# Hybrid layer: attention and gated short convolution, output projection, RMS normalization

A Trainium2 kernel in Tile, and a series of changes to it. Each change is traced through the code, then its result is given.

The kernel runs 20 passes of matrix products: 16 over `w` for the eight projections and four over `wout`. Each pass walks 16 quads of the contraction in the order `ORDERS[p]`; a quad in `SEVENS[p]` uses seven products built from sums of blocks, and every other quad uses eight plain products. Operands `A[q]` stay in SBUF as high and low float32r halves, while weights stream through three-slot rings `raw`, `hi` and `lo`, split by ScalarE and VectorE two units ahead of the matmuls. Attention, convolution and most of the residual, square and gain steps of the final normalization are queued as tasks between matmul blocks; those that need PSUM use banks 1, 5, 6 and 7 while no seven-product quad fills them. Tile dependencies supply the semaphores, but which operand a block reads is fixed by the Python dictionary `A` when the block is traced.

## The reference

~~~python
import math
import jax
import jax.numpy as jnp
from jax import lax
import numpy as np
D_MODEL = 4096
BATCH = 1
SEQ = 256
DEPTH = 1
MIX_W = D_MODEL
HEAD_DIM = 128
ATTN_W = MIX_W // 2
CONV_W = MIX_W - ATTN_W
N_ATTN_HEADS = ATTN_W // HEAD_DIM
N_CONV_GROUPS = CONV_W // HEAD_DIM
BLOCK = 256
TOPK = 3
QCHUNK = 32
CONV_WIDTH = 3
NUM_BUCKETS = 32
MAX_DISTANCE = 128
EPS = 1e-6
PROJ_W = 4 * ATTN_W + 4 * CONV_W
kernel_name = "hymba_moba_shortconv_t5bias"
def rmsnorm(x, g):
    xf = x.astype(jnp.float32)
    y = xf * lax.rsqrt(jnp.mean(xf * xf, axis=-1, keepdims=True) + EPS)
    return (y * g.astype(jnp.float32)).astype(x.dtype)
def rel_bucket(dist):
    n = jnp.maximum(dist, 0)
    max_exact = NUM_BUCKETS // 2
    nf = jnp.maximum(n, 1).astype(jnp.float32)
    large = max_exact + (jnp.log(nf / max_exact) / math.log(MAX_DISTANCE / max_exact)
                         * (NUM_BUCKETS - max_exact)).astype(jnp.int32)
    large = jnp.minimum(large, NUM_BUCKETS - 1)
    return jnp.where(n < max_exact, n, large)
def moba_attention(q, k, v, rel_bias):
    B, S, H, Dh = q.shape
    nb = -(-S // BLOCK)
    s_pad = nb * BLOCK
    pad = ((0, 0), (0, s_pad - S), (0, 0), (0, 0))
    kp = jnp.pad(k, pad)
    vp = jnp.pad(v, pad)
    kb = kp.reshape(B, nb, BLOCK, H, Dh)
    vb = vp.reshape(B, nb, BLOCK, H, Dh)
    kmean = jnp.mean(kb.astype(jnp.float32), axis=2)
    pos = jnp.arange(S)
    qblk = pos // BLOCK
    gate = jnp.einsum('bshd,bnhd->bhsn', q.astype(jnp.float32), kmean)
    past = jnp.arange(nb)[None, :] < qblk[:, None]
    gate = jnp.where(past[None, None], gate, -jnp.inf)
    k_eff = min(TOPK, nb)
    _, sel = lax.top_k(gate, k_eff)
    valid = jnp.arange(k_eff)[None, :] < qblk[:, None]
    kbh = kb.transpose(0, 3, 1, 2, 4)
    vbh = vb.transpose(0, 3, 1, 2, 4)
    bias_tab = rel_bias.T.astype(jnp.float32)
    b_i = jnp.arange(B)[:, None, None, None]
    h_i = jnp.arange(H)[None, :, None, None]
    kin = jnp.arange(BLOCK)
    scale = Dh ** -0.5
    def chunk(c):
        start = c * QCHUNK
        qpos = start + jnp.arange(QCHUNK)
        q_c = lax.dynamic_slice_in_dim(q, start, QCHUNK, 1)
        sel_c = lax.dynamic_slice_in_dim(sel, start, QCHUNK, 2)
        val_c = lax.dynamic_slice_in_dim(valid, start, QCHUNK, 0)
        k_sel = kbh[b_i, h_i, sel_c]
        v_sel = vbh[b_i, h_i, sel_c]
        kpos = sel_c[..., None] * BLOCK + kin
        dist = qpos[None, None, :, None, None] - kpos
        bias_s = bias_tab[h_i[..., None], rel_bucket(dist)]
        l_sel = jnp.einsum('bqhd,bhqnkd->bhqnk', q_c, k_sel).astype(jnp.float32) * scale + bias_s
        l_sel = jnp.where(val_c[None, None, :, :, None], l_sel, -jnp.inf)
        own = start // BLOCK
        k_own = lax.dynamic_slice_in_dim(kp, own * BLOCK, BLOCK, 1)
        v_own = lax.dynamic_slice_in_dim(vp, own * BLOCK, BLOCK, 1)
        dist_o = qpos[:, None] - (own * BLOCK + kin)[None, :]
        bias_o = bias_tab[:, rel_bucket(dist_o)]
        l_own = jnp.einsum('bqhd,bkhd->bhqk', q_c, k_own).astype(jnp.float32) * scale + bias_o[None]
        l_own = jnp.where((dist_o >= 0)[None, None], l_own, -jnp.inf)
        logits = jnp.concatenate([l_sel.reshape(B, H, QCHUNK, k_eff * BLOCK), l_own], axis=-1)
        p = jax.nn.softmax(logits, axis=-1).astype(v.dtype)
        p_sel = p[..., :k_eff * BLOCK].reshape(B, H, QCHUNK, k_eff, BLOCK)
        p_own = p[..., k_eff * BLOCK:]
        return (jnp.einsum('bhqnk,bhqnkd->bqhd', p_sel, v_sel)
                + jnp.einsum('bhqk,bkhd->bqhd', p_own, v_own))
    out = lax.map(chunk, jnp.arange(S // QCHUNK))
    return jnp.moveaxis(out, 0, 1).reshape(B, S, H, Dh)
def short_conv(u, w):
    S = u.shape[1]
    up = jnp.pad(u, ((0, 0), (CONV_WIDTH - 1, 0), (0, 0)))
    y = up[:, 0:S] * w[0]
    for j in range(1, CONV_WIDTH):
        y = y + up[:, j:j + S] * w[j]
    return y
def setup_inputs(seed: int = 0) -> dict:
    key = jax.random.key(seed)
    ks = jax.random.split(key, 8)
    x = jax.random.normal(ks[0], (BATCH, SEQ, D_MODEL), jnp.float32)
    norm_gain = 1.0 + 0.02 * jax.random.normal(ks[1], (DEPTH, D_MODEL), jnp.float32)
    w_in = jax.random.normal(ks[2], (DEPTH, D_MODEL, PROJ_W), jnp.float32) * D_MODEL ** -0.5
    conv_w = jax.random.normal(ks[3], (DEPTH, CONV_WIDTH, CONV_W), jnp.float32) * CONV_WIDTH ** -0.5
    w_out = jax.random.normal(ks[4], (DEPTH, ATTN_W + CONV_W, D_MODEL), jnp.float32) * (ATTN_W + CONV_W) ** -0.5
    rel_bias = 0.5 * jax.random.normal(ks[5], (NUM_BUCKETS, N_ATTN_HEADS), jnp.float32)
    final_gain = 1.0 + 0.02 * jax.random.normal(ks[6], (D_MODEL,), jnp.float32)
    return {"x": x, "norm_gain": norm_gain, "w_in": w_in, "conv_w": conv_w,
            "w_out": w_out, "rel_bias": rel_bias, "final_gain": final_gain}
def reference(x, norm_gain, w_in, conv_w, w_out, rel_bias, final_gain):
    B, S, _ = x.shape
    split_at = [ATTN_W, 2 * ATTN_W, 3 * ATTN_W, 4 * ATTN_W,
                4 * ATTN_W + CONV_W, 4 * ATTN_W + 2 * CONV_W, 4 * ATTN_W + 3 * CONV_W]
    h = x
    for l in range(DEPTH):
        u = rmsnorm(h, norm_gain[l])
        proj = jnp.einsum('bsd,df->bsf', u, w_in[l])
        q, k, v, z_a, hc, b_gate, c_gate, z_c = jnp.split(proj, split_at, axis=-1)
        q = q.reshape(B, S, N_ATTN_HEADS, HEAD_DIM)
        k = k.reshape(B, S, N_ATTN_HEADS, HEAD_DIM)
        v = v.reshape(B, S, N_ATTN_HEADS, HEAD_DIM)
        attn = moba_attention(q, k, v, rel_bias).reshape(B, S, ATTN_W) * jax.nn.silu(z_a)
        conv = b_gate * short_conv(c_gate * hc, conv_w[l]) * jax.nn.silu(z_c)
        mixed = jnp.concatenate([attn, conv], axis=-1)
        h = h + jnp.einsum('bsf,fd->bsd', mixed, w_out[l])
    return rmsnorm(h, final_gain)
_drawn_inputs = setup_inputs
def setup_inputs(seed=0):
    import zlib
    import numpy as np
    out = dict(_drawn_inputs(seed))
    spreads = {}
    factors = {'norm_gain': 3.477, 'final_gain': 7.926, 'rel_bias': 5.913}
    for name, (base, spread) in spreads.items():
        noise = np.random.default_rng([zlib.crc32(name.encode()), seed]).standard_normal(out[name].shape)
        drawn = base * np.exp(spread * noise) if base else spread * noise
        out[name] = jnp.asarray(drawn.astype(out[name].dtype))
    for name, factor in factors.items():
        out[name] = (out[name] * factor).astype(out[name].dtype)
    return out
~~~

## The kernel

This version passes the check below.

~~~python
from contextlib import ExitStack
import numpy as np
import concourse.bass as bass
import concourse.tile as tile
from concourse import mybir
from concourse._compat import with_exitstack
from concourse.masks import make_identity
F32 = mybir.dt.float32
F32R = mybir.dt.float32r
BF16 = mybir.dt.bfloat16
AF = mybir.ActivationFunctionType
ALU = mybir.AluOpType
AX = mybir.AxisListType
P = 128
S = 256
D = 4096
KT = D // P
NQ = KT // 2
H = 16
HG = 4
NDP = 4
EPS = 1e-6
SCALE = 128 ** -0.5
MASKED = -1e30
B = 512
QUAD = 4 * B
WARM = 10
PRE_FROM = 2
T1S = 8
T1_LEAD = 3
COPY = 32
T1_AT = 26
AHEAD = 2
PATS = {"7": "PSPSPSPSPSPSPSPP", "8": "PSPSSPSPSSPSPSPP", "n": "PSPSPSPSSPSPSPSP",
        "9": "PSPSSPSSPSSPSSPP", "m": "PSPSSPSPSSPSPSSP", "e": "PSPSPSPSPSPSSPPP", "f": "PSPSSPSPSSPSSPPP",
        "t": "PSSPSSSPSSPSSSPP"}
KIND = "01tttttt" "ttt9t9t9" "099e"
RING = 3
SLOT = 4
LO = 4
HI = 2
OUT_AT = (12, 18, 20, 26, 30, 40)
TS = (5, 7, 9, 11)
AHEAD_HI = 8
LEAD = 2
KEPT = 13
BUCKETS = 32
COPIES = 32
EDGES = [16, 19, 21, 24, 27, 31, 35, 40, 46, 52, 59, 67, 77, 87, 99, 113]
SEVEN = (0, 2, 4, 6, 8, 10, 12, 14, 11, 9)
EIGHT = (1, 3, 5, 7, 9, 13, 15)
FIRST0 = (1, 3, 5, 7, 0, 9, 2, 8, 4, 10, 6, 12, 11, 14, 13, 15)
FIRST = (1, 3, 5, 7, 0, 9, 8, 2, 6, 4, 10, 11, 12, 13, 14, 15)
SECOND = (0, 11, 2, 4, 1, 6, 3, 8, 5, 10, 7, 12, 9, 14, 13, 15)
SWAP = {1: 2, 2: 1, 3: 5, 5: 3, 4: 6, 6: 4, 7: 8, 8: 7}
N_PAIRS = 16
PAIRS = [x for g in range(4) for x in (((0, 1), g), ((2, 3), g))]
PAIRS += [x for g in range(4) for x in (((4, 6), g), ((7, 5), g))]
def in_order(pattern, seven, eight):
    a, b = iter(seven), iter(eight)
    return tuple(next(a) if x == "S" else next(b) for x in pattern)
def of(pattern):
    seven = SEVEN[:pattern.count("S")]
    eight = dict.fromkeys(EIGHT + SEVEN[len(seven):])
    return in_order(pattern, seven, [q for q in eight if q not in seven]), set(seven)
ORDERS, SEVENS = zip(*([(FIRST0, {8, 10, 12, 14}), (SECOND, {4, 6, 8, 10, 12, 14})]
                       + [of(PATS[k]) for k in KIND[2:N_PAIRS]]
                       + [(FIRST, {8, 6, 10, 12, 14})] + [of(PATS[k]) for k in KIND[N_PAIRS + 1:]]))
BOTH = {q for q in range(NQ) for p in range(N_PAIRS)
        if q in SEVENS[p] and any(q not in SEVENS[x] for x in range(p, N_PAIRS))}
LAST = N_PAIRS + NDP - 1
BACK = dict(zip(((LAST, 2), (LAST, 6)), (q for q in ORDERS[LAST] if q in SEVENS[LAST - 1] - SEVENS[LAST] - BOTH)))
assert set(BACK.values()) | BOTH >= {q for p in range(N_PAIRS, LAST) for q in SEVENS[p] - SEVENS[LAST]}
assert all(q in SEVENS[x] for q in BACK.values() for x in range(N_PAIRS + 1, LAST))
SIZES = [8 if q in BOTH else 7 if any(q in x for x in SEVENS) else 4 for q in range(NQ)]
QUADS = [(p, i, q) for p, order in enumerate(ORDERS) for i, q in enumerate(order)]
PRE = [n for n, (p, i, q) in enumerate(QUADS) if q in SEVENS[p] and p >= PRE_FROM]
RAISE = {(1, 1): 4, (1, 3): 6, (1, 6): 0, (1, 8): 2, (1, 10): 11, (1, 12): 9,
         (N_PAIRS, 6): 0, (N_PAIRS, 8): 2, (N_PAIRS, 10): 4, (N_PAIRS, 12): 11}
M_AT = {(15, 3): 1, (15, 5): 3, (15, 7): 5, (15, 8): 7, (15, 9): 0, (15, 10): 8, (15, 11): 9,
        (15, 13): 2, (15, 14): 6, (15, 15): 4, (16, 0): 10, (16, 2): 11, (16, 3): 12, (16, 5): 13,
        (16, 7): 14, (16, 9): 15}
@with_exitstack
def hymba_layer(ctx: ExitStack, tc: tile.TileContext, xT, xres, gain, w, convw, wout,
                relb, onehot, fgain, out):
    nc = tc.nc
    PSUM = bass.MemoryType.PSUM
    ps_ = ctx.enter_context(tc.tile_pool(name="ps", bufs=1, space=PSUM))
    dram = ctx.enter_context(tc.tile_pool(name="dram", bufs=1, space=bass.MemoryType.DRAM))
    const = ctx.enter_context(tc.tile_pool(name="const", bufs=1, side="left"))
    g_sb = const.tile([P, KT], F32, name="g_sb")
    ident = const.tile([P, P], F32, name="ident")
    make_identity(nc, ident)
    rT = const.tile([P, 2], F32, name="rT")
    rQ = const.tile([P, 2], F32, name="rQ")
    cw = const.tile([P, 16, 3], F32, name="cw")
    sx = const.tile([P, 2, NDP], F32, name="sx")
    ss = const.tile([P, 2, NDP + 1], F32, name="ss")
    const.tile([P, 8], F32, name="pad")
    bias_d = dram.tile([H, COPIES, 384], F32, name="bias_d")
    m_d = dram.tile([NQ, P, 4 * P], F32, name="m_d")
    kt = ctx.enter_context(tc.tile_pool(name="kt", bufs=1, side="left"))
    wp = ctx.enter_context(tc.tile_pool(name="wp", bufs=1, side="left"))
    ep = ctx.enter_context(tc.tile_pool(name="ep", bufs=1, side="left"))
    right = ExitStack()
    pool = right.enter_context(tc.tile_pool(name="attn", bufs=1, side="right"))
    cur = {"pool": pool, "p": 0}
    def bank(n):
        return ps_.tile([P, 512], F32, name=f"p{SWAP[n] if cur['p'] % 2 else n}")
    zero = pool.tile([P, 512], BF16, name="zero", tag="qk", bufs=2)
    nc.vector.memset(zero, 0.0)
    warm = bank(1)
    for _ in range(WARM):
        nc.tensor.matmul(warm, zero[:, :P], zero, start=True, stop=True)
    spare = const.tile([P, 2], F32, name="spare")
    nc.scalar.copy(spare, zero[:, :2])
    A = {}
    def g_at(q):
        return 7 if q in BOTH else 0
    def operands(q):
        A[q] = kt.tile([P, SIZES[q], 2, P], F32R, name=f"k{q}")
        return A[q]
    def sums_of(q, c):
        for dst, a, b, op in ((4, 0, 2, ALU.add), (5, 4, 1, ALU.subtract),
                              (6, 3, 5, ALU.subtract), (g_at(q), 0, 1, ALU.subtract)):
            nc.vector.tensor_tensor(c[:, dst], c[:, a], c[:, b], op)
    def parts(dst, c):
        nc.scalar.copy(dst[:, :, 0], c)
        nc.vector.tensor_tensor(dst[:, :, 1], c, dst[:, :, 0].bitcast(F32), ALU.subtract)
    def x_tile(i):
        if i % 2 == 0:
            cur["xr"] = pool.tile([P, 2, 2, S], F32, name="xr", tag="qk"[i // 2 % 2])
        return cur["xr"][:, i % 2]
    def x_load(i, q):
        xr = x_tile(i)
        nc.sync.dma_start(xr, xT[q].rearrange("p (k t) -> p k t", k=2))
        return xr
    def x_again(q):
        c = ep.tile([P, 8, P], F32, name="c", bufs=2)
        nc.sync.dma_start(c[:, :4], xT[q].rearrange("p (a b) -> p a b", a=4))
        return c
    def scale_again(q, c):
        for j in range(2):
            x = c[:, 2 * j:2 * j + 2]
            nc.scalar.activation(x, x, AF.Copy, scale=g_sb[:, 2 * q + j:2 * q + j + 1])
        return c
    def x_scaled(q, xr):
        c = ep.tile([P, 8, P], F32, name="c", bufs=2)
        for j in range(2):
            nc.scalar.activation(c[:, 2 * j:2 * j + 2], xr[:, j].rearrange("p (a b) -> p a b", a=2),
                                 AF.Copy, scale=g_sb[:, 2 * q + j:2 * q + j + 1])
        return c
    def x_parts(q, xr):
        dst = operands(q)
        if q in SEVENS[0]:
            c = x_scaled(q, xr)
            sums_of(q, c)
            parts(dst, c[:, :SIZES[q]])
            return
        for j in range(2):
            d, xk = dst[:, 2 * j:2 * j + 2], xr[:, j].rearrange("p (a b) -> p a b", a=2)
            g = g_sb[:, 2 * q + j:2 * q + j + 1]
            nc.scalar.activation(d[:, :, 0], xk, AF.Copy, scale=g)
            nc.vector.scalar_tensor_tensor(d[:, :, 1], xk, g, d[:, :, 0].bitcast(F32),
                                           op0=ALU.mult, op1=ALU.subtract)
    def m_load(q):
        c = ep.tile([P, 8, P], F32, name="c", bufs=2)
        nc.sync.dma_start(c[:, :4], m_d[q].rearrange("p (a b) -> p a b", a=4))
        return c
    def m_parts(q, c):
        dst = operands(q)
        if q in SEVENS[N_PAIRS]:
            sums_of(q, c)
            parts(dst, c[:, :SIZES[q]])
        else:
            parts(dst[:, :4], c[:, :4])
    def made_up(q, c):
        sums_of(q, c)
        parts(A[q][:, 4:7], c[:, 4:7])
        parts(A[q][:, g_at(q):g_at(q) + 1], c[:, g_at(q):g_at(q) + 1])
    def squares(n):
        p, t = divmod(n, 2)
        if n == 0:
            cur["xq"] = ep.tile([P, 4, B], F32, name="es")
        xq = cur["xq"][:, 2 * t:2 * t + 2].rearrange("p n c -> p (n c)")
        nc.sync.dma_start(xq, xres[p][:, t * 2 * B:(t + 1) * 2 * B])
        nc.scalar.activation(xq, xq, AF.Square, accum_out=sx[:, t, p:p + 1])
    def rsqrt(dst, v, n):
        s = const.tile([P, n], F32, name="rs_s", tag=f"rs_s{n}")
        nc.scalar.activation(s, v, AF.Sqrt)
        nc.vector.reciprocal(dst, s)
        for i in range(n):
            nc.vector.scalar_tensor_tensor(s[:, i:i + 1], dst[:, i:i + 1], v[:, i:i + 1], s[:, i:i + 1],
                                           op0=ALU.mult, op1=ALU.add)
        nc.vector.reciprocal(dst, s)
    def token_scale():
        s2 = const.tile([P, 2], F32, name="s2x")
        nc.vector.tensor_reduce(s2, sx, axis=AX.X, op=ALU.add)
        nc.vector.tensor_scalar(s2, s2, 0.25 / D, 0.25 * EPS, op0=ALU.mult, op1=ALU.add)
        rsqrt(rT, s2, 2)
        nc.vector.tensor_scalar(rQ, rT, SCALE, None, op0=ALU.mult)
    def r_(t):
        return rT[:, t:t + 1]
    def bias_rows():
        tab = pool.tile([BUCKETS + 1, H], F32, name="tab", tag="pt", bufs=4)
        nc.vector.memset(tab, MASKED)
        nc.sync.dma_start(tab[:BUCKETS], relb)
        oh = pool.tile([BUCKETS + 1, 384], F32, name="oh", tag="pt", bufs=4)
        nc.sync.dma_start(oh, onehot)
        ps = bank(5)
        nc.tensor.matmul(ps[:H, :384], tab, oh, start=True, stop=True)
        row = pool.tile([H, 384], F32, name="row", tag="pt", bufs=4)
        nc.vector.tensor_copy(row, ps[:H, :384])
        return row
    def bias_store(row):
        nc.sync.dma_start(bias_d, row[:, None, :].to_broadcast([H, COPIES, 384]))
    V, Z, Q, K, QK, SM, PT, AM, BT, MT = [{} for _ in range(10)]
    def bias_load(g, n):
        if n == 0:
            BT[g] = pool.tile([P, HG, 384], F32, name="bt")
        a, (c0, c1, at) = n // 2 * COPIES, ((0, S, P - 1), (S, 384, S - 1))[n % 2]
        nc.sync.dma_start(BT[g][a:a + COPIES, :, c0:c1],
                          bass.AP(tensor=bias_d.tensor,
                                  offset=bias_d.offset + g * HG * COPIES * 384 + at - a,
                                  ap=[[383, COPIES], [COPIES * 384, HG], [1, c1 - c0]]))
    def turn(h, n):
        g, c = h // HG, (h % HG) * P
        ps = bank(n)
        for i, src in enumerate((Q, K)):
            for t in range(2):
                nc.tensor.transpose(ps[:, i * S + t * P:i * S + (t + 1) * P], src[g][:, t, c:c + P], ident)
        QK[h] = pool.tile([P, 512], F32, name="qk", bufs=2)
        nc.scalar.copy(QK[h], ps)
    def scores(h, n):
        qk, lg = QK.pop(h), BT[h // HG][:, h % HG]
        ps = bank(n)
        nc.tensor.matmul(ps[:, :S], qk[:, P:S], qk[:, S:], start=True, stop=True)
        nc.tensor.matmul(ps[:, S:384], qk[:, :P], qk[:, S:384], start=True, stop=True)
        nc.vector.tensor_tensor(lg, ps[:, :384], lg, ALU.add)
        st = pool.tile([P, 6], F32, name="st", bufs=5)
        for i, (a, b) in enumerate(((0, S), (S, 384))):
            nc.vector.tensor_reduce(st[:, i:i + 1], lg[:, a:b], axis=AX.X, op=ALU.max, negate=True)
            nc.scalar.activation(lg[:, a:b], lg[:, a:b], AF.Exp, bias=st[:, i:i + 1],
                                 accum_out=st[:, 2 + i:3 + i])
        SM[h] = lg, st
    def probs(h, n):
        ps = bank(n)
        lg, st = SM[h]
        nc.vector.reciprocal(st[:, 4:6], st[:, 2:4])
        for j in range(3):
            nc.tensor.transpose(ps[:, j * P:(j + 1) * P], lg[:, j * P:(j + 1) * P], ident)
        PT[h] = pool.tile([P, 384], F32, name="pt", bufs=4)
        nc.scalar.copy(PT[h], ps[:, :384])
    def values(h, n):
        g, c = h // HG, (h % HG) * P
        v, pt = V[g][:, :, c:c + P], PT.pop(h)
        st = SM.pop(h)[1]
        ps = bank(n)
        nc.tensor.matmul(ps[:, :P], pt[:, S:], v[:, 0], start=True, stop=True)
        nc.tensor.matmul(ps[:, P:S], pt[:, :P], v[:, 0], start=True, stop=False)
        nc.tensor.matmul(ps[:, P:S], pt[:, P:S], v[:, 1], start=False, stop=True)
        AM[h] = pool.tile([P, 2, P], F32, name="am", bufs=2)
        for t in range(2):
            nc.vector.scalar_tensor_tensor(AM[h][:, t], ps[:, t * P:(t + 1) * P], st[:, 5 - t:6 - t],
                                           Z[g][:, t, c:c + P], op0=ALU.mult, op1=ALU.mult)
    def m_tile(k):
        if k % 2 == 0:
            if k < H:
                t = ep.tile([P, 8, P], F32, name="c", bufs=2)[:, :4].rearrange("p (k a) c -> p k (a c)", k=2)
            else:
                t = cur["pool"].tile([P, 2, S], F32, name="mt", bufs=2)
            MT[k // 2] = t
        return MT[k // 2][:, k % 2]
    def m_store(k):
        if k % 2:
            nc.sync.dma_start(m_d[k // 2], MT.pop(k // 2).rearrange("p k t -> p (k t)"))
    def mixed(h, n):
        am = AM.pop(h)
        ps = bank(n)
        for t in range(2):
            nc.tensor.transpose(ps[:, t * P:(t + 1) * P], am[:, t], ident)
        nc.scalar.copy(m_tile(h), ps[:, :S])
        m_store(h)
    cv = {}
    right2 = ExitStack()
    def open_conv():
        right.close()
        cur["pool"] = right2.enter_context(tc.tile_pool(name="conv", bufs=1, side="right"))
        nc.sync.dma_start(cw, convw)
    def conv(k, n):
        j = (k % 4) * P
        s, b = cv["s"][:, :, j:j + P], cv["b"][:, :, j:j + P]
        ps = bank(n)
        for t in range(2):
            nc.tensor.transpose(ps[:, t * P:(t + 1) * P], s[:, t], ident)
        for t in range(2):
            nc.tensor.transpose(ps[:, S + t * P:S + (t + 1) * P], b[:, t], ident)
        y = cur["pool"].tile([P, S], F32, name="y", bufs=4)
        nc.scalar.activation(y, ps[:, :S], AF.Copy, scale=cw[:, k, 2:3])
        for i in (1, 2):
            nc.vector.scalar_tensor_tensor(y[:, i:], ps[:, :S - i], cw[:, k, 2 - i:3 - i], y[:, i:],
                                           op0=ALU.mult, op1=ALU.add)
        nc.vector.tensor_tensor(m_tile(16 + k), ps[:, S:], y, ALU.mult)
        m_store(16 + k)
    ENDS = ((3, 1, 1), (2, 1, 0), (4, 0, 0), (8, 0, 1))
    def early(acc):
        es = cur["es"] = ep.tile([P, 4, B], F32, name="es")
        nc.scalar.copy(es[:, 0], acc[1])
        nc.vector.tensor_tensor(es[:, 1], acc[6], es[:, 0], ALU.add)
        nc.vector.tensor_tensor(es[:, 2], acc[7], es[:, 1], ALU.add)
        nc.vector.tensor_tensor(es[:, 1::2], acc[5][:, None, :].to_broadcast([P, 2, B]), es[:, 1:3], ALU.subtract)
    def part(t, n):
        return cur["es"][:, 2 * (1 - t) + n]
    def scaled(e, r):
        nc.scalar.activation(e, e, AF.Copy, scale=r)
    def two_done(dsts, rows):
        for b_, t, n in ENDS:
            nc.vector.scalar_tensor_tensor(dsts[n][:, t], cur["acc"][b_], rows[n][:, t:t + 1], part(t, n),
                                           op0=ALU.mult, op1=ALU.add)
    def qk_end(g):
        Q[g], K[g] = (pool.tile([P, 2, B], F32, name=x) for x in "qk")
        two_done((Q[g], K[g]), (rQ, rT))
    def vz_end(g):
        V[g], Z[g] = (pool.tile([P, 2, B], F32, name=x, tag=y) for x, y in ("vq", "zk"))
        two_done((V[g], Z[g]), (rT, rT))
        nc.scalar.activation(Z[g], Z[g], AF.Silu)
    def hc_end(g):
        if g == 0:
            open_conv()
        h, s = cur["pool"].tile([P, 2, B], F32, name="ch", tag="hz"), cur["pool"].tile([P, 2, B], F32, name="s")
        cv["s"] = s
        two_done((h, s), (rT, rT))
        nc.vector.tensor_tensor(s, s, h, ALU.mult)
    def zb_end(g):
        z, b = cur["pool"].tile([P, 2, B], F32, name="cz", tag="hz"), cur["pool"].tile([P, 2, B], F32, name="b")
        cv["b"] = b
        two_done((z, b), (rT, rT))
        nc.scalar.activation(z, z, AF.Silu)
        nc.vector.tensor_tensor(b, b, z, ALU.mult)
    fin = {}
    def open_out():
        right2.close()
        fin["pool"] = ctx.enter_context(tc.tile_pool(name="fin", bufs=1, side="right"))
        fin["hg"] = fin["pool"].tile([P, 2, D], F32, name="hg")
        out_load(0)
    def out_load(p):
        nc.sync.dma_start(fin["hg"][:, :, 2 * p * B:2 * (p + 1) * B], xres[p].rearrange("p (t f) -> p t f", t=2))
    def gain_load(p):
        gf = fin["gf"] = ep.tile([P, 8, P], F32, name="c", bufs=2).rearrange("p n c -> p (n c)")
        nc.sync.dma_start(gf, bass.AP(tensor=fgain.tensor, offset=fgain.offset + p * 2 * B,
                                      ap=[[0, P], [1, 2 * B]]))
    def row_of(p, t):
        return fin["hg"][:, t, 2 * p * B:2 * (p + 1) * B]
    def pair_of(t):
        return cur["es"][:, 2 * (1 - t):2 * (2 - t)].rearrange("p n c -> p (n c)")
    def out_early(p, acc):
        early(acc)
        if p == NDP - 1:
            for t in (0, 1):
                added(p, t)
        gain_load(p)
    def out_end(p):
        for b_, t, n in ENDS:
            nc.vector.tensor_tensor(part(t, n), cur["acc"][b_], part(t, n), ALU.add)
    def added(p, t):
        nc.vector.tensor_tensor(row_of(p, t), row_of(p, t), pair_of(t), ALU.add)
    def squared(p, t):
        nc.scalar.activation(pair_of(t), row_of(p, t), AF.Square, accum_out=ss[:, t, p:p + 1])
    def gained(p, t):
        nc.vector.tensor_tensor(row_of(p, t), row_of(p, t), fin["gf"], ALU.mult)
    def last_end(t, acc_):
        n = acc_ in (3, 8)
        row = row_of(NDP - 1, t)[:, n * B:(n + 1) * B]
        nc.vector.tensor_tensor(row, cur["acc"][acc_], row, ALU.add)
        at = NDP - (acc_ in (3, 4))
        nc.scalar.activation(part(t, n), row, AF.Square, accum_out=ss[:, t, at:at + 1])
    def summed(t):
        s2 = fin["s", t] = const.tile([P, 2], F32, name="s2", bufs=2)
        nc.vector.tensor_reduce(s2[:, 1:], ss[:, t, :NDP], axis=AX.X, op=ALU.add)
        nc.vector.tensor_scalar(s2[:, 1:], s2[:, 1:], 0.25 / D, 0.25 * EPS, op0=ALU.mult, op1=ALU.add)
    def finish(t):
        s2, at = fin["s", t], NDP
        nc.vector.tensor_scalar(s2[:, :1], ss[:, t, at:at + 1], 0.25 / D, s2[:, 1:], op0=ALU.mult, op1=ALU.add)
        rf = const.tile([P, 1], F32, name="rf", bufs=2)
        rsqrt(rf, s2[:, :1], 1)
        for n, (a, b) in enumerate(((0, 512), (512, 1024), (1024, 2048), (2048, 3072), (3072, 4096))):
            row = fin["hg"][:, t, a:b]
            if n == 2:
                nc.scalar.activation(row, row, AF.Copy, scale=rf)
            elif n == 4:
                nc.vector.scalar_tensor_tensor(row, row, rf, fin["gf"], op0=ALU.mult, op1=ALU.mult)
            else:
                nc.vector.tensor_scalar(row, row, rf, None, op0=ALU.mult)
            nc.sync.dma_start(out[t * P:(t + 1) * P, a:b], row)
    quads = QUADS
    raws, xrs, halves, sums, kept_at = {}, {}, {}, {}, []
    t1_d = [dram.tile([COPY, P * B // COPY], F32, name=f"t1_{j}") for j in range(T1S)]
    t1s, t1_next = {}, [0]
    def source(n):
        return w[n] if n < w.shape[0] else wout[n - w.shape[0]]
    def parted(n):
        flat = source(n).rearrange("p c -> (p c)")
        return flat[:P * B].rearrange("(a c) -> a c", a=COPY), flat[P * B:].rearrange("(p c) -> p c", p=P)
    def by_rows(t1):
        return t1.rearrange("a (r c) -> (a r) c", c=B)
    def first_sum(n):
        t1 = t1s[n] = t1_d[PRE.index(n) % T1S]
        b12, rest = parted(n)
        nc.sync.dma_start(t1, b12)
        nc.gpsimd.dma_start(by_rows(t1), rest[:, :B], accum_op=ALU.add)
    def load(n):
        if n >= len(quads):
            return
        p, i, q = quads[n]
        raw = raws[n] = wp.tile([P, QUAD], F32, name="raw", bufs=AHEAD + 1)
        src = source(n)
        if p == 0:
            if i == 0:
                nc.scalar.dma_start(g_sb, gain)
                xr = xrs[q] = x_tile(i)
                nc.scalar.dma_start(xr[:, 1], xT[q][:, S:])
            else:
                xrs[q] = x_load(i, q)
        if n < LEAD:
            for j in range(4):
                nc.sync.dma_start(raw[:, j * B:(j + 1) * B], src[:, j * B:(j + 1) * B])
                if n == 0 and j == 0:
                    nc.sync.dma_start(xrs[q][:, 0], xT[q][:, :S])
        elif n in PRE:
            nc.sync.dma_start(raw[:, :B], by_rows(t1s.pop(n)))
            last = nc.sync.dma_start(raw[:, B:], parted(n)[1])
        else:
            last = nc.sync.dma_start(raw, src)
        if n >= T1_AT and len(t1s) < T1_LEAD and t1_next[0] < len(PRE):
            with tc.issue_after(last.ins):
                first_sum(PRE[t1_next[0]])
            t1_next[0] += 1
    def units_of(n):
        p, i, q = quads[n]
        if q in SEVENS[p]:
            return [(n, "raw", 0, (((4, 5),), ((1, 1),), ((6, 3),), ((3, 2),))),
                    (n, "sum", 0, (((5, 6),), ((g_at(q), 7),), ((2, 4),)))]
        a, b = (((1, 3), (0, 8)), ((1, 2), (0, 4))), (((3, 3), (2, 8)), ((3, 2), (2, 4)))
        if n < LEAD or p == N_PAIRS + NDP - 1 and i >= KEPT:
            return [(n, "raw", 0, a), (n, "raw", 2, b)]
        return [(n, "raw", 0, a + b)]
    units = [u for n in range(len(quads)) for u in units_of(n)]
    def split(u):
        n, kind, at, products = units[u]
        first = u == 0 or units[u - 1][0] != n
        p, i, q = quads[n]
        if first:
            load(n + AHEAD)
            if p == 0:
                x_parts(q, xrs.pop(q))
            if q in SEVENS[p]:
                raw = raws[n].rearrange("p (b c) -> p b c", b=4)
                k = sum(x in SEVENS[p] for x in ORDERS[p][:i])
                if k % 2 and N_PAIRS <= p < N_PAIRS + NDP - 1:
                    t = fin["hg"][:, 0, D - 3 * B:].rearrange("p (b c) -> p b c", b=3)
                else:
                    t = (cur["pool"] if k % 2 and p < N_PAIRS else wp).tile([P, 3, B], F32, name="sum")
                sums[n] = t
                if n not in PRE:
                    nc.vector.tensor_tensor(raw[:, 0], raw[:, 0], raw[:, 1], ALU.add)
                nc.vector.tensor_tensor(t[:, 0], raw[:, 0], raw[:, 2], ALU.subtract)
                nc.vector.tensor_tensor(t[:, 1:], raw[:, 1::2], t[:, :1].to_broadcast([P, 2, B]), ALU.subtract)
        src = raws[n] if kind == "raw" else sums[n].rearrange("p b c -> p (b c)")
        m = len(products) * B
        src = src[:, at * B:at * B + m]
        if p == N_PAIRS + NDP - 1 and i >= KEPT:
            spot = ORDERS[p][2 * len(kept_at):]
            kept_at.append(u)
            hi, lo = (kt.tile([P, SIZES[k], 2, P], F32R, name=f"k{k}")
                      .rearrange("p n h c -> p (n h c)") for k in spot[:2])
        else:
            hi = wp.tile([P, SLOT * B], F32R, name="hi", bufs=RING)
            lo = wp.tile([P, SLOT * B], F32R, name="lo", bufs=RING)
        step = B if n < LEAD else m if m < 4 * B else LO * B
        for a in range(0, m, step):
            half = step if step < 2 * HI * B else HI * B
            for b in range(a, a + step, half):
                nc.scalar.copy(hi[:, b:b + half], src[:, b:b + half])
            c = slice(a, a + step)
            nc.vector.tensor_tensor(lo[:, c], src[:, c], hi[:, c].bitcast(F32), ALU.subtract)
        halves[u] = hi, lo
    def tasks_of(p):
        t = {}
        def put(at, f, *a):
            t.setdefault(at, []).append((f, a))
        if p < 8 and p % 2:
            for at, f, j, n in ((4, turn, 0, 1), (5, turn, 1, 6), (7, scores, 0, 7), (8, scores, 1, 5),
                                (9, turn, 2, 1), (11, probs, 0, 6), (12, turn, 3, 7), (13, scores, 2, 5),
                                (14, probs, 1, 1), (15, scores, 3, 6)):
                put(at, f, p // 2 * HG + j, n)
        elif 2 <= p <= 8:
            for j, (at, banks) in enumerate(zip(((4, 8), (6, 10), (8, 12), (11, 14)),
                                                ((1, 7), (6, 1), (5, 5), (7, 6)))):
                for f, a_, n in zip((values, mixed), at, banks):
                    put(a_, f, (p - 2) // 2 * HG + j, n)
        elif p == N_PAIRS + 1:
            put(8, root_table)
        elif p in (10, 12, 14):
            for j in range(4):
                put(4 + 3 * j, conv, (p - 10) // 2 * 4 + j, (7, 5, 1, 6)[j])
        return t
    def heads_of(p):
        if p <= 8 and p % 2 == 0 and p:
            return {6: [(probs, (p // 2 * HG - 2, 1))], 7: [(probs, (p // 2 * HG - 1, 6))]}
        if p == N_PAIRS:
            t = {9 + 4 * j: [(conv, (12 + j, (1, 6, 7, 5)[j]))] for j in range(4)}
            t[23] = [(open_out, ())]
            return t
        if p > N_PAIRS:
            return {OUT_AT[j]: [(f, (p - N_PAIRS - 1, t))] for j, (f, t) in
                    enumerate((f, t) for f in (added, squared, gained) for t in (1, 0))}
        return {}
    def root_table():
        nc.scalar.activation(spare[:, :1], cur["es"][:, 0, :1], AF.Square)
        nc.scalar.activation(spare[:, 1:], spare[:, :1], AF.Sqrt)
    ENDERS = ([x for g in range(4) for x in ((qk_end, g), (vz_end, g))]
              + [x for g in range(4) for x in ((hc_end, g), (zb_end, g))])
    m_order = list(M_AT.values())
    m_raw = {}
    acc = {}
    for n in range(AHEAD):
        load(n)
    split(0)
    split(1)
    last_seven = [max(i for i, q in enumerate(o) if q in SEVENS[p]) for p, o in enumerate(ORDERS)]
    plan = {}
    for u, (n, kind, at, products) in enumerate(units):
        for pr in products:
            for a_, b_ in pr:
                plan.setdefault((quads[n][0], b_), []).append((u, a_))
    first_of = {pb: x[0] for pb, x in plan.items()}
    last_of = {pb: x[-1] for pb, x in plan.items()}
    def block(u, hi, lo, b0, a_, b_, what="hl"):
        p, i, q = quads[units[u][0]]
        h_, l_ = hi[:, b0 * B:(b0 + 1) * B], lo[:, b0 * B:(b0 + 1) * B]
        s0, s1 = first_of[p, b_] == (u, a_), last_of[p, b_] == (u, a_)
        if s0 and "h" in what:
            acc[b_] = bank(b_)
        a, b = A[q][:, a_, 0], A[q][:, a_, 1]
        if "h" in what:
            nc.tensor.matmul(acc[b_], a, h_, start=s0, stop=False)
            nc.tensor.matmul(acc[b_], b, h_, start=False, stop=False)
        if "l" in what:
            nc.tensor.matmul(acc[b_], a, l_, start=False, stop=s1)
    behind, tasks, kept, raised = None, {}, [], {}
    for u, (n, kind, at, products) in enumerate(units):
        p, i, q = quads[n]
        cur["p"] = p
        start_of_quad = u == 0 or units[u - 1][0] != n
        end_of_quad = u + 1 == len(units) or units[u + 1][0] != n
        early_now = end_of_quad and i == last_seven[p]
        if u + 2 < len(units) and not early_now:
            split(u + 2)
        if start_of_quad and i == 0:
            behind, tasks = 0, heads_of(p)
            if p > N_PAIRS and p != N_PAIRS + NDP - 2:
                out_load(p - N_PAIRS)
        hi, lo = halves.pop(u)
        late = u in kept_at
        if late:
            kept.append((u, hi, lo, products))
        todo = [(b0, a_, b_) for b0, pr in enumerate(products) for a_, b_ in pr
                if not (late and b_ in (3, 2))]
        g = AHEAD_HI if len(products) > 2 and not late else 1
        for j0 in range(0, len(todo), g):
            for x in todo[j0:j0 + g] if g > 1 else ():
                block(u, hi, lo, *x, what="h")
            for x in todo[j0:j0 + g]:
                block(u, hi, lo, *x, what="l" if g > 1 else "hl")
                if behind is not None:
                    behind += 1
                    for f, args in tasks.pop(behind, []):
                        f(*args)
        if not end_of_quad:
            continue
        if p == 0:
            if 4 <= i < 4 + 2 * NDP:
                squares(i - 4)
            if i == 0:
                row = bias_rows()
            if i == 12:
                token_scale()
        if (p, i) == (1, 0):
            bias_store(row)
        if p in (1, 2, 4, 6) and 4 <= i < 12:
            bias_load(p // 2, i - 4)
        if i == last_seven[p]:
            assert not tasks
            behind, tasks = 0, tasks_of(p)
            if p < N_PAIRS:
                early(acc)
                rows = (rQ if p < 8 and p % 2 == 0 else rT, rT)
                for j, (_, t, c) in enumerate(ENDS):
                    tasks.setdefault(TS[j] if i < NQ - 2 else 4 + j, []).append((scaled, (part(t, c), rows[c][:, t:t + 1])))
            else:
                out_early(p - N_PAIRS, acc)
            split(u + 2)
        if (p, i) == (N_PAIRS + NDP - 2, NQ - 1):
            out_load(NDP - 2)
        if (p, i) in M_AT:
            if not m_raw:
                m_raw[M_AT[p, i]] = m_load(M_AT[p, i])
            at = m_order.pop(0)
            assert at == M_AT[p, i]
            m_parts(at, m_raw.pop(at))
            if m_order:
                m_raw[m_order[0]] = m_load(m_order[0])
        if (p, i + 1) in RAISE:
            q = RAISE[p, i + 1]
            raised[q] = x_again(q) if p < N_PAIRS else m_load(q)
        if (p, i) in RAISE:
            q = RAISE[p, i]
            made_up(q, scale_again(q, raised.pop(q)) if p < N_PAIRS else raised.pop(q))
        if (p, i + 1) in BACK:
            raised[BACK[p, i + 1]] = m_load(BACK[p, i + 1])
        if (p, i) in BACK:
            parts(A[BACK[p, i]][:, :1], raised.pop(BACK[p, i])[:, :1])
        if i == NQ - 1:
            assert not tasks, (p, tasks)
            cur["acc"] = dict(acc)
            if p < N_PAIRS:
                ENDERS[p][0](ENDERS[p][1])
            elif p < N_PAIRS + NDP - 1:
                out_end(p - N_PAIRS)
    last_end(0, 4)
    summed(0)
    last_end(0, 8)
    finish(0)
    for acc_ in (3, 2):
        for u, hi, lo, products in kept:
            for b0, pr in enumerate(products):
                for a_, b_ in pr:
                    if b_ == acc_:
                        block(u, hi, lo, b0, a_, b_)
        last_end(1, acc_)
        if acc_ == 3:
            summed(1)
    finish(1)
_OUTS = [((S, D), "float32")]
def _layout(x, norm_gain, w_in, conv_w, w_out, rel_bias, final_gain):
    def blocks(src, p, c1, c2):
        b1, b2 = src[:, :, c1:c1 + B], src[:, :, c2:c2 + B]
        made = []
        for i, q in enumerate(ORDERS[p]):
            first, rest = b2[2 * q], np.concatenate((b1[2 * q], b2[2 * q + 1], b1[2 * q + 1]), axis=1)
            if NQ * p + i in PRE:
                made.append(np.concatenate((first.reshape(-1), rest.reshape(-1))).reshape(P, QUAD))
            else:
                made.append(np.concatenate((first, rest), axis=1))
        return made
    w = w_in[0].reshape(KT, P, 4 * 4096)
    w_quads = []
    for p, ((c1, c2), g) in enumerate(PAIRS):
        w_quads += blocks(w, p, c1 * 2048 + g * B, c2 * 2048 + g * B)
    w_quads = np.stack(w_quads)
    wo = w_out[0].reshape(KT, P, D)
    wo_quads = []
    for p in range(NDP):
        wo_quads += blocks(wo, N_PAIRS + p, 2 * p * B, (2 * p + 1) * B)
    wo_quads = np.stack(wo_quads)
    dist = 255 - np.arange(384)
    bucket = np.where(dist < 0, BUCKETS,
                      np.where(dist < 16, dist, 15 + np.searchsorted(EDGES, dist, side="right")))
    onehot = (bucket[None, :] == np.arange(BUCKETS + 1)[:, None]).astype(np.float32)
    return {
        "xT": x[0].T.reshape(NQ, 2, P, S).transpose(0, 2, 1, 3).reshape(NQ, P, 2 * S),
        "xres": x[0].reshape(2, P, NDP, 2 * B).transpose(2, 1, 0, 3).reshape(NDP, P, 4 * B),
        "gain": norm_gain[0].reshape(KT, P).T,
        "w": w_quads,
        "convw": conv_w[0].reshape(3, 16, P).transpose(2, 1, 0),
        "wout": wo_quads,
        "relb": rel_bias,
        "onehot": onehot,
        "fgain": final_gain,
    }
def kernel(**inputs):
    import concourse.bacc as _bacc
    from concourse.bass_utils import run_bass_kernel_spmd as _run
    laid = _layout(**{k: np.asarray(v) for k, v in inputs.items()})
    nc = _bacc.Bacc("TRN2", target_bir_lowering=False, num_devices=1,
                    dynamic_dma_scratch_size=1024)
    arrays, args = {}, []
    for name, a in laid.items():
        a = np.ascontiguousarray(a)
        arrays[f"in_{name}_dram"] = a
        args.append(nc.dram_tensor(f"in_{name}_dram", a.shape, mybir.dt.from_np(a.dtype),
                                   kind="ExternalInput").ap())
    for i, (shape, dtype) in enumerate(_OUTS):
        dt = mybir.dt.from_np(np.dtype(dtype))
        args.append(nc.dram_tensor(f"out_{i}_dram", shape, dt, kind="ExternalOutput").ap())
    with tile.TileContext(nc) as tc:
        hymba_layer(tc, *args)
    r = _run(nc, [arrays], core_ids=[0])
    return r.results[0]["out_0_dram"][None]
~~~

## The check

Each version is built for the chip and then run in the instruction-level simulator with its race detector on. The run must end, and the outputs must be finite and agree with the reference within bounds. A version can fail by a data race (a PSUM bank conflict among them), a semaphore race, a deadlock, NaN or inf, wrong values, a read of memory that it has not written, or a refusal by the build. The simulator fills memory that was never written with NaN and refuses most reads of bytes that still belong to an earlier tile. Tile gives a tile its slot at its first write; tiles of one tag take their slots in the order in which the code first writes them, while other ready work may be reordered; a deadlock over slots is found when the kernel is built.

## Change 1, to the kernel above

~~~diff
--- before.py
+++ after.py
@@ -33,7 +33,7 @@
 AHEAD = 2
 PATS = {"7": "PSPSPSPSPSPSPSPP", "8": "PSPSSPSPSSPSPSPP", "n": "PSPSPSPSSPSPSPSP",
         "9": "PSPSSPSSPSSPSSPP", "m": "PSPSSPSPSSPSPSSP", "e": "PSPSPSPSPSPSSPPP", "f": "PSPSSPSPSSPSSPPP",
-        "t": "PSSPSSSPSSPSSSPP"}
+        "t": "PSSPSSSPSSSPSSPP"}
 KIND = "01tttttt" "ttt9t9t9" "099e"
 RING = 3
 SLOT = 4
@@ -353,8 +353,7 @@
         return fin["hg"][:, t, 2 * p * B:2 * (p + 1) * B]
     def pair_of(t):
         return cur["es"][:, 2 * (1 - t):2 * (2 - t)].rearrange("p n c -> p (n c)")
-    def out_early(p, acc):
-        early(acc)
+    def out_early(p):
         if p == NDP - 1:
             for t in (0, 1):
                 added(p, t)
@@ -393,7 +392,7 @@
                 nc.vector.tensor_scalar(row, row, rf, None, op0=ALU.mult)
             nc.sync.dma_start(out[t * P:(t + 1) * P, a:b], row)
     quads = QUADS
-    raws, xrs, halves, sums, kept_at = {}, {}, {}, {}, []
+    raws, xrs, halves, sums, kept_at, ends = {}, {}, {}, {}, [], {}
     t1_d = [dram.tile([COPY, P * B // COPY], F32, name=f"t1_{j}") for j in range(T1S)]
     t1s, t1_next = {}, [0]
     def source(n):
@@ -464,7 +463,9 @@
                 if n not in PRE:
                     nc.vector.tensor_tensor(raw[:, 0], raw[:, 0], raw[:, 1], ALU.add)
                 nc.vector.tensor_tensor(t[:, 0], raw[:, 0], raw[:, 2], ALU.subtract)
-                nc.vector.tensor_tensor(t[:, 1:], raw[:, 1::2], t[:, :1].to_broadcast([P, 2, B]), ALU.subtract)
+                made = nc.vector.tensor_tensor(t[:, 1:], raw[:, 1::2], t[:, :1].to_broadcast([P, 2, B]),
+                                               ALU.subtract)
+                tc.keep_in_program_order(made)
         src = raws[n] if kind == "raw" else sums[n].rearrange("p b c -> p (b c)")
         m = len(products) * B
         src = src[:, at * B:at * B + m]
@@ -480,10 +481,13 @@
         for a in range(0, m, step):
             half = step if step < 2 * HI * B else HI * B
             for b in range(a, a + step, half):
-                nc.scalar.copy(hi[:, b:b + half], src[:, b:b + half])
+                cast = nc.scalar.copy(hi[:, b:b + half], src[:, b:b + half])
             c = slice(a, a + step)
-            nc.vector.tensor_tensor(lo[:, c], src[:, c], hi[:, c].bitcast(F32), ALU.subtract)
+            low = nc.vector.tensor_tensor(lo[:, c], src[:, c], hi[:, c].bitcast(F32), ALU.subtract)
+            if kind == "raw" and q in SEVENS[p]:
+                tc.keep_in_program_order(low)
         halves[u] = hi, lo
+        ends[u] = cast.ins, low.ins
     def tasks_of(p):
         t = {}
         def put(at, f, *a):
@@ -592,13 +596,14 @@
         if i == last_seven[p]:
             assert not tasks
             behind, tasks = 0, tasks_of(p)
+            with tc.issue_after(ends[u + 1][0]), tc.issue_after(ends[u + 1][1]):
+                early(acc)
             if p < N_PAIRS:
-                early(acc)
                 rows = (rQ if p < 8 and p % 2 == 0 else rT, rT)
                 for j, (_, t, c) in enumerate(ENDS):
                     tasks.setdefault(TS[j] if i < NQ - 2 else 4 + j, []).append((scaled, (part(t, c), rows[c][:, t:t + 1])))
             else:
-                out_early(p - N_PAIRS, acc)
+                out_early(p - N_PAIRS)
             split(u + 2)
         if (p, i) == (N_PAIRS + NDP - 2, NQ - 1):
             out_load(NDP - 2)
~~~

The change reorders one of the quad patterns, pins some vector subtractions to program order, and queues the instructions of `early` behind the cast and subtraction recorded in `ends[u + 1]`. Two things are to be checked: whether `ends[u + 1]` is filled before `early` is traced and waits on nothing `early` must release, and whether `PRE`, `t1s` and `_layout` agree on the new order.

`early_now` is true only in the last unit u of the last S quad, which is a `sum` unit. Unit u-1 is the `raw` unit of the same quad, so its iteration did not skip the split and filled `ends[u + 1]`. The recorded cast and subtraction read the next quad's `raw` and write `hi` and `lo`. With `RING = 3` these take the slots of unit u-2, whose blocks are traced and add into banks opened in this pass; in the last pass they take `k1` and `k0`, read at indices 0 and 1. `early` frees banks 1, 5, 6 and 7 and writes `es`. Neither instruction needs those, so the edges close no circle. Pinning keeps `made` and `low` in the order in which they are traced, and the waits above all run from earlier to later in that order.

The new "t" keeps ten S, the last at index 13, and swaps quads 14 and 7 at indices 10 and 11. `PRE` comes from `QUADS`; `load` tests `n in PRE` and `_layout` tests `NQ * p + i in PRE`. Loads 26, 27 and 28 start sums 33, 34 and 36, and each later load that pops one starts the next while any are left, so `t1s` holds the next three. Pass 15 keeps "9", so `M_AT` replaces only operands already read.

Verdict: it passes the check.

Result: the version passed the check.

## Change 2, to the kernel above

~~~diff
--- before.py
+++ after.py
@@ -34,7 +34,7 @@
 PATS = {"7": "PSPSPSPSPSPSPSPP", "8": "PSPSSPSPSSPSPSPP", "n": "PSPSPSPSSPSPSPSP",
         "9": "PSPSSPSSPSSPSSPP", "m": "PSPSSPSPSSPSPSSP", "e": "PSPSPSPSPSPSSPPP", "f": "PSPSSPSPSSPSSPPP",
         "t": "PSSPSSSPSSPSSSPP"}
-KIND = "01tttttt" "ttt9t9t9" "099e"
+KIND = "01tttttt" "tt999999" "099e"
 RING = 3
 SLOT = 4
 LO = 4
@@ -48,7 +48,7 @@
 COPIES = 32
 EDGES = [16, 19, 21, 24, 27, 31, 35, 40, 46, 52, 59, 67, 77, 87, 99, 113]
 SEVEN = (0, 2, 4, 6, 8, 10, 12, 14, 11, 9)
-EIGHT = (1, 3, 5, 7, 9, 13, 15)
+EIGHT = (1, 3, 5, 7, 13, 15)
 FIRST0 = (1, 3, 5, 7, 0, 9, 2, 8, 4, 10, 6, 12, 11, 14, 13, 15)
 FIRST = (1, 3, 5, 7, 0, 9, 8, 2, 6, 4, 10, 11, 12, 13, 14, 15)
 SECOND = (0, 11, 2, 4, 1, 6, 3, 8, 5, 10, 7, 12, 9, 14, 13, 15)
~~~

The change gives passes 10 to 15 the nine-S pattern and drops quad 9 from `EIGHT`, so patterns where it takes eight products list it later. Two things are to be checked: whether slots 0 to 3 of `A[9]` hold plain blocks when those passes read them, and whether pass 15 has finished with the old `A[9]` when `M_AT` calls `m_parts(9)`.

Quad 9 is in `SEVENS[2]` to `SEVENS[9]` and absent from passes 10 to 15, so `BOTH` holds 9, `SIZES[9]` is 8 and `g_at(9)` is 7. `x_parts` fills slots 0 to 3 in pass 0. `made_up`, at `(1, 12): 9`, writes slots 4 to 6 and slot 7. The plain blocks stay in place for the eight products, which read slots 0 to 3.

In pass 15 pattern "9" has P at indices 0, 2, 5, 8, 11, 14 and 15. `EIGHT` plus the rest of `SEVEN` now reads 1, 3, 5, 7, 13, 15, 9, so quad 13 stands at index 11 and quad 9 at index 15. `M_AT` still has `(15, 11): 9`: at that point `m_parts` calls `operands(9)`, which rebinds `A[9]` to a tile holding `m_d[9]`.

`block` looks up `A[q]` when it is traced, so at index 15 all eight products multiply projection weights by mixed activations in place of scaled x. The new slots 0 to 3 are written, so the values are finite. `PAIRS[15]` is `((7, 5), 3)`: the convolution's gates come out wrong in their last 512 columns, and these flow into the output.

Verdict: it gives wrong values.

Result: the version gave wrong values.

~~~text
output 0 (1, 256, 4096): relative error 1.366e+00 (under 2e-2 is asked for); farthest at (0, 223, 3112): 30.472557067871094 for -22.736419677734375
~~~

## Change 3, to the kernel above

~~~diff
--- before.py
+++ after.py
@@ -202,14 +202,14 @@
     def r_(t):
         return rT[:, t:t + 1]
     def bias_rows():
-        tab = pool.tile([BUCKETS + 1, H], F32, name="tab", tag="pt", bufs=4)
+        tab = pool.tile([BUCKETS + 1, H], F32, name="tab", tag="lg", bufs=2)
         nc.vector.memset(tab, MASKED)
         nc.sync.dma_start(tab[:BUCKETS], relb)
-        oh = pool.tile([BUCKETS + 1, 384], F32, name="oh", tag="pt", bufs=4)
+        oh = pool.tile([BUCKETS + 1, 384], F32, name="oh", tag="bt", bufs=2)
         nc.sync.dma_start(oh, onehot)
         ps = bank(5)
         nc.tensor.matmul(ps[:H, :384], tab, oh, start=True, stop=True)
-        row = pool.tile([H, 384], F32, name="row", tag="pt", bufs=4)
+        row = pool.tile([H, 384], F32, name="row", tag="lg", bufs=2)
         nc.vector.tensor_copy(row, ps[:H, :384])
         return row
     def bias_store(row):
~~~

The change moves `tab` and `row` in `bias_rows` to a tag `lg` and `oh` to the tag `bt`, each with two buffers instead of the four of `pt`. Two things are to be checked: whether the `attn` pool still fits in SBUF beside the other pools with these tags, and whether `row` keeps its slot until `bias_store` has read it.

Counted from the tile shapes, each rounded up to 32 bytes, a partition holds 97,280 bytes of `kt`, 79,872 of `wp`, 16,384 of `ep`, 1,280 of `const` and 32,928 of `attn` before the change: 227,744 in all. Tag `pt` keeps four slots for `PT`, so `lg` comes on top with 2 × 1,536 bytes, giving 230,816. The Trainium skill's page "SBUF — State Buffer" gives 224 KiB, which is 229,376 bytes, so the bytes do not fit. Here addresses are assigned only after this kernel's `tile` calls are traced, so a fault raised by one of these calls is met sooner.

Tag `lg` has two users: `tab` takes one slot and `row` the other. Nothing else asks for `lg`, and `row` keeps its slot until its last read, in `bias_store` at `(1, 0)`.

The third place is `bt`. `oh` opens that tag with `bufs=2` in pass 0. In pass 1 at i = 4, `bias_load(0, 0)` runs `BT[g] = pool.tile([P, HG, 384], F32, name="bt")`, which has no tag and takes its name as one. It states no count, so it has the pool's `bufs=1`. One tag is one set of slots and cannot have both two and one, so the build stops at this call.

Verdict: the build refuses it.

Result: the version was refused by the build.

~~~text
AssertionError: In a pool, same tags must have the same bufs, align_bytes and offset, but bufs 1 != 2 or align_bytes 32 != 32 or offset None != None for bt
  line 697, in kernel: hymba_layer(tc, *args)
  line 591, in hymba_layer: bias_load(p // 2, i - 4)
  line 220, in bias_load: BT[g] = pool.tile([P, HG, 384], F32, name="bt")
~~~

## Change 4, to the kernel above

~~~diff
--- before.py
+++ after.py
@@ -48,7 +48,7 @@
 COPIES = 32
 EDGES = [16, 19, 21, 24, 27, 31, 35, 40, 46, 52, 59, 67, 77, 87, 99, 113]
 SEVEN = (0, 2, 4, 6, 8, 10, 12, 14, 11, 9)
-EIGHT = (1, 3, 5, 7, 9, 13, 15)
+EIGHT = (1, 3, 5, 7, 13, 15)
 FIRST0 = (1, 3, 5, 7, 0, 9, 2, 8, 4, 10, 6, 12, 11, 14, 13, 15)
 FIRST = (1, 3, 5, 7, 0, 9, 8, 2, 6, 4, 10, 11, 12, 13, 14, 15)
 SECOND = (0, 11, 2, 4, 1, 6, 3, 8, 5, 10, 7, 12, 9, 14, 13, 15)
~~~

The change drops quad 9 from `EIGHT`, so that `of` lists it last among the eight-product quads of any pattern that does not give it seven products. Two things are to be checked: whether the kept units of the last pass take only `kt` tiles whose reads are done, and whether every pass-15 product of quad 9 is traced before `M_AT` replaces `A[9]`.

Pattern "e" has S at indices 1, 3, 5, 7, 9, 11 and 12, and its eight-product list is now 1, 3, 5, 7, 13, 15, 14, 11, 9. `ORDERS[19]` becomes 1, 0, 3, 2, 5, 4, 7, 6, 13, 8, 15, 10, 12, 14, 11, 9. The six kept units take the tiles of the first twelve quads, two each. The last pair, `k15` and `k10`, is split during index 14, after its reads at indices 10 and 11. The kept quads 14, 11 and 9 are not among the twelve, and a kept unit's 1,024 columns fit the smallest tile, 4 × 2 × 128. That place holds.

In pass 15, pattern "9" has P at indices 0, 2, 5, 8, 11, 14 and 15, filled by 1, 3, 5, 7, 13, 15, 9. Quad 9 therefore stands at index 15. `M_AT` has `(15, 11): 9`, so after index 11 `m_parts` calls `operands(9)` and rebinds `A[9]` to blocks of `m_d[9]`.

`block` reads `A[q]` at trace time. The eight products of quad 9 in pass 15 are traced four quads later and pair its projection weights with mixed activations. The slots are written, so finite but wrong gates for the last 512 convolution columns reach the output.

Verdict: it gives wrong values.

Result: the version gave wrong values.

~~~text
output 0 (1, 256, 4096): relative error 1.366e+00 (under 2e-2 is asked for); farthest at (0, 223, 3112): 30.47256088256836 for -22.736419677734375
~~~

## Change 5, to the kernel above

~~~diff
--- before.py
+++ after.py
@@ -34,7 +34,7 @@
 PATS = {"7": "PSPSPSPSPSPSPSPP", "8": "PSPSSPSPSSPSPSPP", "n": "PSPSPSPSSPSPSPSP",
         "9": "PSPSSPSSPSSPSSPP", "m": "PSPSSPSPSSPSPSSP", "e": "PSPSPSPSPSPSSPPP", "f": "PSPSSPSPSSPSSPPP",
         "t": "PSSPSSSPSSPSSSPP"}
-KIND = "01tttttt" "ttt9t9t9" "099e"
+KIND = "01tttttt" "tt999999" "099e"
 RING = 3
 SLOT = 4
 LO = 4
~~~

The change gives passes 10, 12 and 14 the pattern with nine seven-product quads in place of ten, so quad 9 takes eight products in passes 10 to 15. Two things are to be checked: whether `A[9]` still holds its four plain blocks in slots 0 to 3 there, and whether the tasks queued after the last S quad run out before each pass ends.

Quad 9 is in `SEVENS[2]` to `SEVENS[9]` and not in `SEVENS[10]`, so `BOTH` holds 9, `SIZES[9]` is 8 and `g_at(9)` is 7. `x_parts` writes slots 0 to 3 in pass 0, and `made_up` at `(1, 12)` writes slots 4 to 6 and 7. The eight products read slots 0 to 3, which nothing rewrites before `m_parts(9)` at `(15, 11)`. In pass 15 the P indices 0, 2, 5, 8, 11, 14, 15 take 1, 3, 5, 7, 9, 13, 15. Quad 9 is index 11 itself, and its blocks are traced before the end-of-quad code rebinds `A[9]`.

Pattern "9" has its last S at index 13, leaving two P quads of eight blocks, so `behind` reaches 16. Passes 10, 12 and 14 put `conv` at 4, 7, 10 and 13; `scaled` stands at 5, 7, 9 and 11. The largest is 13, so `assert not tasks` holds. `conv` uses banks 7, 5, 1 and 6, which no product outside an S quad fills in these passes and which `early` has read first. `PRE` and `_layout` both follow `ORDERS`, so weights and partial sums match the new order.

Verdict: it passes the check.

Result: the version passed the check.

## Change 6, on top of change 5

~~~diff
--- before.py
+++ after.py
@@ -60,9 +60,8 @@
     a, b = iter(seven), iter(eight)
     return tuple(next(a) if x == "S" else next(b) for x in pattern)
 def of(pattern):
-    seven = SEVEN[:pattern.count("S")]
-    eight = dict.fromkeys(EIGHT + SEVEN[len(seven):])
-    return in_order(pattern, seven, [q for q in eight if q not in seven]), set(seven)
+    n = pattern.count("S")
+    return in_order(pattern, SEVEN[:n], EIGHT + SEVEN[n:]), set(SEVEN[:n])
 ORDERS, SEVENS = zip(*([(FIRST0, {8, 10, 12, 14}), (SECOND, {4, 6, 8, 10, 12, 14})]
                        + [of(PATS[k]) for k in KIND[2:N_PAIRS]]
                        + [(FIRST, {8, 6, 10, 12, 14})] + [of(PATS[k]) for k in KIND[N_PAIRS + 1:]]))
@@ -202,10 +201,10 @@
     def r_(t):
         return rT[:, t:t + 1]
     def bias_rows():
-        tab = pool.tile([BUCKETS + 1, H], F32, name="tab", tag="pt", bufs=4)
+        tab = pool.tile([BUCKETS + 1, H], F32, name="tab", tag="lg", bufs=2)
         nc.vector.memset(tab, MASKED)
         nc.sync.dma_start(tab[:BUCKETS], relb)
-        oh = pool.tile([BUCKETS + 1, 384], F32, name="oh", tag="pt", bufs=4)
+        oh = pool.tile([BUCKETS + 1, 384], F32, name="oh", tag="bt", bufs=2)
         nc.sync.dma_start(oh, onehot)
         ps = bank(5)
         nc.tensor.matmul(ps[:H, :384], tab, oh, start=True, stop=True)
~~~

The change makes `of` concatenate `EIGHT` with the rest of `SEVEN` without filtering, and moves `tab` and `oh` to the tags `lg` and `bt` with two buffers each. Two things are to be checked: whether each order from `of` names all sixteen quads exactly once for every pattern in `KIND`, and whether the `attn` pool with the new tags fits in SBUF.

Pattern "t" has ten S and six P. `SEVEN[:10]` already contains 9, and the unfiltered `EIGHT` supplies 1, 3, 5, 7, 9, 13 to the six P. Quad 9 then appears twice and quad 15 never, in passes 2 to 9. The second 9, at index 14, also counts as S, so `last_seven` is 14 and eight blocks remain for pass 2, whose tasks reach 14; `assert not tasks` would stop there. Patterns "9" and "e" still name every quad once. This fault first acts in pass 2, and `_layout` and the set checks at the top accept the order.

For the pool, `lg` holds only `tab`, 2 × 64 bytes. `oh` needs 1,536 bytes and opens tag `bt` with `bufs=2` during pass 0. In pass 1 at i = 4, `bias_load(0, 0)` calls `BT[g] = pool.tile([P, HG, 384], F32, name="bt")`. Without a tag that tile takes its name, and without a count it takes the `bufs=1` of `attn`.

Tiles of one tag share one set of slots, so `bt` cannot have two and also one. The count is contradicted while tracing pass 1, before pass 2 and before bytes are laid out, and the build stops at that call.

Verdict: the build refuses it.

Result: the version was refused by the build.

~~~text
AssertionError: In a pool, same tags must have the same bufs, align_bytes and offset, but bufs 1 != 2 or align_bytes 32 != 32 or offset None != None for bt
  line 696, in kernel: hymba_layer(tc, *args)
  line 590, in hymba_layer: bias_load(p // 2, i - 4)
  line 219, in bias_load: BT[g] = pool.tile([P, HG, 384], F32, name="bt")
~~~
